# A change to a kernel

A Trainium2 kernel in raw Bass. Each change is traced through the code before it is run; then its result is given, and at the end why.

## The inputs

From the reference program:

~~~python
D_MODEL = 1024
BATCH = 1
SEQ = 128
DEPTH = 1
DEC_BATCH = 1
DEC_SEQ = 512
PAST_LEN = 128
GRID_W = 64
MLSTM_WIDTH = 1024
MLSTM_HEADS = 4
MLSTM_HEAD_DIM = MLSTM_WIDTH // MLSTM_HEADS
MLSTM_CHUNK = 64
S5_WIDTH = 512
S5_GROUP = 16
S5_GROUPS = S5_WIDTH // S5_GROUP
S5_STATE = 64
N_EXPERTS = 16
EXPERT_FF = 1536
CAPACITY_FACTOR = 2
N_DIRS = 2
N_MOD = 6
EPS = 1e-6
IN_SPLITS = [MLSTM_WIDTH, 2 * MLSTM_WIDTH, 3 * MLSTM_WIDTH, 4 * MLSTM_WIDTH,
             4 * MLSTM_WIDTH + 4 * MLSTM_HEADS,
             4 * MLSTM_WIDTH + 4 * MLSTM_HEADS + S5_WIDTH,
             4 * MLSTM_WIDTH + 4 * MLSTM_HEADS + S5_WIDTH + D_MODEL]
IN_COLS = 4 * MLSTM_WIDTH + 4 * MLSTM_HEADS + S5_WIDTH + 2 * D_MODEL
kernel_name = "hybrid_mlstm_s5_ec_diffusion_step"
~~~

The reference program's inputs, by name, type and shape:

~~~text
x_prompt: float32 [1, 128, 1024]
x_sample: float32 [1, 512, 1024]
state_mlstm_C: float32 [1, 1, 2, 4, 256, 256]
state_mlstm_n: float32 [1, 1, 2, 4, 256]
state_mlstm_m: float32 [1, 1, 2, 4]
state_s5_re: float32 [1, 1, 2, 32, 64]
state_s5_im: float32 [1, 1, 2, 32, 64]
c: float32 [1, 1024]
c_ctx: float32 [1024]
w_ada: float32 [1, 1024, 6144]
b_ada: float32 [1, 6144]
norm_mix: float32 [1, 1024]
norm_ffn: float32 [1, 1024]
w_in: float32 [1, 1024, 6672]
b_gate: float32 [1, 4, 4]
head_norm: float32 [1, 4, 256]
s5_a_re: float32 [1, 2, 32, 64]
s5_a_im: float32 [1, 2, 32, 64]
s5_log_dt: float32 [1, 2, 32]
s5_b_re: float32 [1, 32, 64, 16]
s5_b_im: float32 [1, 32, 64, 16]
s5_c_re: float32 [1, 2, 32, 16, 64]
s5_c_im: float32 [1, 2, 32, 16, 64]
s5_d: float32 [1, 512]
w_glu: float32 [1, 512, 512]
b_glu: float32 [1, 512]
w_pA: float32 [1, 1024, 1024]
w_pB: float32 [1, 512, 1024]
w_out: float32 [1, 1024, 1024]
w_router: float32 [1, 1024, 16]
b_router: float32 [1, 16]
w_e1: float32 [1, 16, 1024, 1536]
w_e3: float32 [1, 16, 1024, 1536]
w_e2: float32 [1, 16, 1536, 1024]
norm_final: float32 [1024]
~~~

## The kernel

This version passes the check below. Parts that the changes do not touch are left out, as marked.

~~~python
from contextlib import ExitStack
import numpy as np
import concourse.bass as bass
from concourse import mybir
F32 = mybir.dt.float32
F32R = mybir.dt.float32r
U32 = mybir.dt.uint32
I32 = mybir.dt.int32
ALU = mybir.AluOpType
ACT = mybir.ActivationFunctionType
AX = mybir.AxisListType
P = 128
D = 1024
KD = D // P
LAT, CTX = 512, 128
TOK = LAT + CTX
TH = TOK // 2
NT = TOK // P
H, DH = 4, 256
MW = H * DH
SW, GC, GN, SP_ = 512, 16, 32, 64
L = 8
JL, JC = LAT // L, CTX // L
J = JL + JC
NS_ = (JL + 1) + (JC + 1)
QG = 8
NQ = GN // QG
# ... lines 28 to 37 left out
C_U = C_G + 4 * H
C_GA = C_U + SW
C_GB = C_GA + D
# ... lines 41 to 47 left out
        self.eng, self.sem, self.n = eng, sem, 0
# ... lines 49 to 52 left out
def program(nc, ar, out):
    with ExitStack() as ctx:
        def sb(name, shape, dt=F32, stack=None):
            return (stack or ctx).enter_context(nc.sbuf_tensor(name, shape, dt))
        sems = {}
        def sem(name):
            if name not in sems:
                sems[name] = ctx.enter_context(nc.semaphore(name))
            return sems[name]
# ... lines 62 to 67 left out
        PS = [ctx.enter_context(nc.psum_tensor(f"bank{i}", [P, 512], F32)) for i in range(8)]
        par = sb("par", [P, PC_N])
        consts = sb("consts", [P, 3, P])
        ident, mask_f, mask_b = consts[:, 0, :], consts[:, 1, :], consts[:, 2, :]
# ... lines 72 to 74 left out
        xT = sb("xT", [P, KD, TOK])
        rsb = sb("rsb", [P, TOK])
# ... lines 77 to 79 left out
        hT = sb("hT", [P, KD, TOK])
        acts = ctx.enter_context(ExitStack())
        place = sb("place", [P, 3 * NRAW, 2048])
        W = place[:, 0:2 * NSLOT].rearrange("p (s x) n -> p s (x n)", x=2)
        spare = place[:, 2 * NSLOT:3 * NRAW].rearrange("p x n -> p (x n)")
        hbT = sb("hbT", [P, 4, TOK], F32, acts)
# ... lines 86 to 98 left out
        def piece(src, freed_by, value):
            plan.append((src, freed_by, value, (1 + len(plan) - CH_H) % NSLOT))
        for h in range(H):
            piece(ar["w_qk"][h], "qk_done", 5 * (h + 1))
# ... lines 103 to 115 stand in the diff
            piece(ar["w_out"][m], "parts_ready", ends[f"O{m}"])
        landed, before, per_slot, last_in = [], [], [0] * NSLOT, [None] * NSLOT
        for c, (_, _, _, slot) in enumerate(plan):
# ... lines 119 to 128 left out
        def load_weights(eng, upto):
            while issued[0] < min(upto, len(plan)):
                c = issued[0]
                if before[c] is not None:
                    eng.wait_ge(sem(plan[before[c]][1]), plan[before[c]][2])
                src, _, _, slot = plan[c]
                eng.dma_start(W[:, slot, 0:src.shape[1]], src).then_inc(sem(f"ring{slot}"), 16)
                issued[0] += 1
        def have_weights(eng, c):
# ... lines 138 to 155 stand in the diff
        def dve_ada(dve, c, bank):
            dve.wait_ge(sem("ada_turned"), c + 1)
            dve.tensor_tensor(modT[:, 4 * c:4 * c + 4, :], PS[bank][:, 0:8].rearrange("p (n s) -> p n s", s=2),
                              bc(par[:, PC_BADA + 4 * c:PC_BADA + 4 * c + 4].unsqueeze(2), [P, 4, 2]),
                              ALU.add).then_inc(sem("mod_in"), 1)
# ... lines 161 to 166 stand in the diff
                pe.wait_ge(sem("squares"), 8 * n + k + 1)
# ... lines 168 to 170 left out
        def act_square(act, n, k):
            if k >= 2:
                act.wait_ge(sem("squares_summed"), 8 * n + k - 1)
            act.activation(sq[:, k % 2, :], xT[:, k, :], ACT.Square).then_inc(sem("squares"), 1)
# ... lines 175 to 179 left out
        def act_rms(act, n, tmp):
            act.wait_ge(sem("inverse_mean"), n + 1)
            act.activation(rsb[:], tmp[:], ACT.Sqrt).then_inc(sem("rms"), 1)
        def dve_normalise(dve, n):
            dve.wait_ge(sem("rms"), n + 1)
            for k in range(KD):
                if k >= 2:
                    dve.wait_ge(sem("modulated"), 8 * n + k - 1)
                dve.tensor_tensor(sq[:, k % 2, :], xT[:, k, :], rsb[:], ALU.mult).then_inc(sem("normalised"), 1)
# ... lines 189 to 207 left out
        U = sb("U", [P, GN, J], F32, s5)
        CA = sb("CA", [P, 2, QG, L + 1, GC], F32, s5)
# ... lines 210 to 216 left out
        with ExitStack() as st:
# ... lines 218 to 226 left out
            def _(sp):
                sp.dma_start(par[:], ar["par"]).then_inc(sem("par_in"), 16)
                sp.dma_start(s5p[:], ar["s5p"]).then_inc(sem("s5p_in"), 16)
                load_weights(sp, 1)
                sp.dma_start(consts[:], ar["consts"]).then_inc(sem("consts_in"), 16)
                load_weights(sp, 2)
                sp.dma_start(xT[:], ar["xT"]).then_inc(sem("x_in"), 16)
                sp.dma_start(posT[:], ar["posT"]).then_inc(sem("x_in"), 16)
                load_weights(sp, 3)
                sp.dma_start(s5bc[:], ar["s5bc"]).then_inc(sem("s5bc_in"), 16)
                load_weights(sp, 4)
                sp.dma_start(s5d[:], ar["s5d"]).then_inc(sem("small_in"), 16)
                sp.dma_start(gpar[:], ar["gpar"]).then_inc(sem("small_in"), 16)
# ... lines 240 to 245 stand in the diff
                pool.memset(cs[:], 0.0).then_inc(sem("c_cleared"), 1)
# ... lines 247 to 260 left out
                for t in range(NT):
                    pool.dma_start(ar["moe"][t * P:(t + 1) * P, :], zero[:]).then_inc(sem("moe_zero"), 16)
# ... lines 263 to 281 left out
                    act.wait_ge(sem("x_pos"), k + 1)
# ... lines 283 to 288 left out
            def _(pe):
                pe.wait_ge(sem("c_silu"), 1)
                pe.wait_ge(sem("sel4_set"), 1)
                pe_ada(pe, 0, 0)
                pe_ada(pe, 1, 1)
                pe.wait_ge(sem("meanw_set"), 1)
                pe_mean_square(pe, 0)
                for c in (2, 3):
                    pe.wait_ge(sem("mod_in"), c - 1)
                    pe_ada(pe, c, c % 2)
            @block.vector
            def _(dve):
# ... lines 301 to 344 left out
                F, B = slice(0, SP_), slice(SP_, P)
# ... lines 346 to 365 left out
                    dve.tensor_tensor(xT[:, k, 0:LAT], xT[:, k, 0:LAT], posT[:, k], ALU.add).then_inc(sem("x_pos"), 1)
# ... lines 367 to 369 left out
                dve.wait_ge(sem("mod_in"), 4)
                dve_gain(dve, 0, PC_NMIX).then_inc(sem("gain_ready"), 1)
                dve_normalise(dve, 0)
        CB = W[:, 0, 0:2048].rearrange("p (r g x) -> p r g x", r=2, g=QG)
        CT = W[:, 0, 2048:4096].rearrange("p (r g x) -> p r g x", r=2, g=QG)
        t8 = hbT[:].rearrange("p a b -> p (a b)")[:, 0:2 * QG * (L + 1) * GC].rearrange("p (x g m) -> p x g m", x=2, g=QG)
        ud = ar["u"].rearrange("(m g c) (i j) -> m i c g j", m=4, c=GC, i=L)
        def turn_u(sp, m):
# ... lines 378 to 380 left out
            for i in range(L):
                sp.dma_start(U[GC * i:GC * i + GC, QG * m:QG * m + QG, :], ud[m, i]).then_inc(sem(f"u_in{m}"), 16)
        def coefficients_in(eng, p, q):
            g = slice(QG * q, QG * q + QG)
            s = [P, QG, L, GC]
            if q:
                eng.wait_ge(sem("cb_turned"), 4 * q)
# ... lines 388 to 396 left out
            eng.tensor_tensor(ci, ta, tb_, ALU.add).then_inc(sem("cb_ready"), 1)
            eng.wait_ge(sem("cb_ready"), q + 1)
        def coefficients_out(eng, p, q):
# ... lines 400 to 403 left out
            ta, tb_ = (t8[:, x].rearrange("p g (i c) -> p g i c", c=GC) for x in range(2))
# ... lines 405 to 411 stand in the diff
            p(eng.tensor_tensor(tb_, pi, br, ALU.mult))
            p(eng.tensor_tensor(CA[:, 1], ta, tb_, ALU.add))
            eng.tensor_scalar(CA[:, 1], CA[:, 1], -1.0, 1.0, ALU.mult, ALU.mult).then_inc(sem("ca_ready"), 1)
            eng.wait_ge(sem("ca_ready"), q + 1)
        with ExitStack() as st:
            g16 = sb("g16", [16, TOK], F32, st)
            G = W[0:H, 2, 0:4 * TOK].rearrange("h (g t) -> h g t", g=4)
# ... lines 419 to 427 left out
            def _(sp):
                sp.wait_ge(sem("gates_copied"), 2)
                for g in range(4):
                    sp.dma_start(G[:, g, :], g16[H * g:H * g + H, :]).then_inc(sem("gates_turned"), 16)
                for m in range(3):
                    turn_u(sp, m)
# ... lines 434 to 439 stand in the diff
            @block.tensor
# ... lines 441 to 519 left out
        with ExitStack() as st:
            n3 = 2 * QG * NS_
            Et, V, Z = (W[:, 2, x * n3:(x + 1) * n3].rearrange("p (r g n) -> p r g n", r=2, g=QG) for x in range(3))
            Xp = sq[:].rearrange("p a b -> p (a b)").rearrange("p (r g j) -> p r g j", r=2, g=QG)
            CAo = spare[:, 4096:6144].rearrange("p (r g x) -> p r g x", r=2, g=QG)
            bbz = sb("bbz", [P, 2, 2, QG, GC], F32, st)
            Kt = sb("Kt", [GC, QG, (2 * L - 1) * GC], F32, st)
# ... lines 527 to 531 left out
            F, B = slice(0, SP_), slice(SP_, P)
            block = st.enter_context(nc.Block())
            @block.sync
            def _(sp):
# ... lines 536 to 540 left out
                for q in range(NQ):
# ... lines 542 to 544 left out
                    for i in range(L):
                        sp.dma_start(T[GC * i:GC * i + GC, :, :],
                                     Kt[:, :, (L - 1 - i) * GC:(2 * L - 1 - i) * GC]).then_inc(sem("toeplitz_in"), 16)
                    load_weights(sp, CH_A + 2 * q + 3)
                sp.wait_ge(sem("xfin_ready"), NQ)
# ... lines 550 to 597 stand in the diff
                    pe.wait_ge(sem("toeplitz_in"), 128 * (q + 1))
                    if q:
                        pe.wait_ge(sem("z_copied"), 2 * q)
                    for g in range(QG):
                        dst = PS[g // 4][0:J, (g % 4) * P:(g % 4 + 1) * P]
                        pe.matmul(dst, U[:, QG * q + g, :], T[:, g, :], start=True, stop=False)
                        for r in range(2):
# ... lines 605 to 650 stand in the diff
                    for r in range(2):
                        dst = CAo[:, r].rearrange("p g (i c) -> p g i c", c=GC)
# ... lines 653 to 669 stand in the diff
                v = chain(dve, "dve")
                cx = slice(JL + 1, NS_)
                v(dve.memset(bbz[:], 0.0))
# ... lines 673 to 679 stand in the diff
                    ins.then_inc(sem("bbz_ready"), 1)
# ... lines 681 to 706 left out
                    dve.wait_ge(sem("lags_copied"), 4 * q + 4)
# ... lines 708 to 711 left out
                    dve.wait_ge(sem("v_copied"), 4 * q + 4)
# ... lines 713 to 738 left out
                    ins.then_inc(sem("xp_copied"), 1)
# ... lines 740 to 743 left out
        with ExitStack() as st:
            zT = sb("zT", [P, 4, TOK], F32, st)
            gz = sb("gz", [P, 4, TOK], F32, st)
            sg = sb("sg", [P, 2, TOK], F32, st)
# ... lines 748 to 750 left out
            def _(sp):
                sp.dma_start(wgl[:].rearrange("p k n -> p (k n)"), ar["w_glu"]).then_inc(sem("wglu_in"), 16)
                load_weights(sp, CH_H + NSLOT)
# ... lines 754 to 773 left out
            def _(act):
                act.wait_ge(sem("z_in"), 8)
                for m in range(4):
                    act.activation(gz[:, m, :], zT[:, m, :], ACT.Gelu_apprx_tanh).then_inc(sem("gelu"), 1)
                for m in range(4):
                    act.wait_ge(sem("glu_done"), m + 1)
                    if m >= 2:
                        act.wait_ge(sem("hb_ready"), m - 1)
                    b = par[:, PC_BGLU + m:PC_BGLU + m + 1]
                    act.activation(sg[:, m % 2, 0:LAT], PS[4 + m % 2][:, :], ACT.Sigmoid, bias=b)
                    act.activation(sg[:, m % 2, LAT:TOK], PS[6 + m % 2][:, 0:CTX], ACT.Sigmoid,
                                   bias=b).then_inc(sem("glu_sig"), 1)
            @block.vector
            def _(dve):
                for b in range(8):
                    dve.wait_ge(sem("z_turned"), b + 1)
                    dst = zT[:, b // 2, :].rearrange("p (j i) -> p i j", i=L)[:, 4 * (b % 2):4 * (b % 2) + 4, :]
                    dve.tensor_copy(dst, PS[b % 4][:, 0:4 * J].rearrange("p (i j) -> p i j", i=4)
                                    ).then_inc(sem("z_in"), 1)
                dve.wait_ge(sem("gelu"), 4)
                for m in range(4):
                    dve.wait_ge(sem("glu_sig"), m + 1)
                    dve.tensor_tensor(hbT[:, m, :], gz[:, m, :], sg[:, m % 2, :], ALU.mult).then_inc(sem("hb_ready"), 1)
        s5.close()
        haT = spare[:, 0:KD * TOK].rearrange("p (k t) -> p k t", k=KD)
        with ExitStack() as st:
            qk = sb("qk", [P, 2, 4, TOK], F32, st)
# ... lines 801 to 822 left out
            def _(sp):
                for h in range(H):
                    if h:
                        sp.wait_ge(sem("pv_done"), 10 * h)
                    for d in range(2):
                        sp.dma_start(C0[:, 2 * d:2 * d + 2, :], Cn[h, d]).then_inc(sem("c0_in"), 16)
                    load_weights(sp, CH_H + 2 * h + 4)
                load_weights(sp, CH_M + NSLOT)
            @block.gpsimd
            def _(pool):
                for h in range(H):
# ... lines 834 to 839 stand in the diff
                def proj_wait(u):
# ... lines 841 to 942 left out
                for h in range(H):
# ... lines 944 to 952 stand in the diff
                a = chain(act, "act")
# ... lines 954 to 965 left out
                def out_vo(h):
                    for t in range(NT):
# ... lines 968 to 970 left out
                        act.activation(og[:, h % 2, t, :], PS[u % 2][:, DH:2 * DH],
                                       ACT.Sigmoid).then_inc(sem("proj_copied"), 1)
                def decays(h):
                    act.wait_ge(sem("negmd_ready"), h + 1)
                    for s in range(NT):
                        for d in range(2):
                            col = colT[:, s, d, h:h + 1]
                            if s == 4:
                                act.activation(Pm[:, d, PW - CTX:PW], negMd[:, d, LAT:TOK], ACT.Exp, bias=col)
                                at = TOK - 1 if d == 0 else LAT
# ... lines 981 to 999 left out
                def finish(h):
# ... lines 1001 to 1011 left out
                    for n in range(4):
                        act.wait_ge(sem("c_done"), 4 * h + n + 1)
                        act.activation(Co[:, n, :], PS[6 + n % 2][:, 0:DH + 1], ACT.Copy).then_inc(sem("co_ready"), 1)
                out_qk(0)
                out_vo(0)
                for h in range(H):
# ... lines 1018 to 1026 stand in the diff
                v = chain(dve, "dve")
                def weigh(h):
# ... lines 1029 to 1080 left out
                dve.tensor_copy(selH[:], bc(ident[0:H, 0:H].unsqueeze(2), [H, H, P])).then_inc(sem("sel_ready"), 1)
# ... lines 1082 to 1087 left out
        for e in range(E + 1):
            for name in ("w1", "w3"):
                moe_pieces += [(name, e, c) for c in range(4) if e < E]
            moe_pieces += [("w2", e - 1, c) for c in range(4) if e]
        piece_at = {x: n for n, x in enumerate(moe_pieces)}
        flat = place[:].rearrange("p x n -> p (x n)")
        SLOTS = (4096, 12288, 15360, 8192, 0)
        ring_tail = []
        def ring(n):
            s = n % NR
            if s < len(SLOTS):
                return flat[:, SLOTS[s]:SLOTS[s] + PIECE]
            return ring_tail[0][:, s - len(SLOTS), :]
        def load_piece(sp, n):
            name, e, c = moe_pieces[n]
# ... lines 1103 to 1109 stand in the diff
            a_h = sb("a_h", [P, RING, TOK], F32R, st)
            a_l = sb("a_l", [P, RING, TOK], F32R, st)
            w_h = sb("w_h", [P, RING, 512], F32R, st)
# ... lines 1113 to 1120 stand in the diff
            def after_step(n, kinds, leave):
                if n >= AHEAD:
                    kind, m, k = steps[n - AHEAD]
                    if kind in kinds and ends[kind + str(m)] == n - AHEAD + 1:
                        leave(kind, m)
            block = st.enter_context(nc.Block())
# ... lines 1127 to 1132 stand in the diff
                    load_piece(sp, n)
                sp.wait_ge(sem("parts_ready"), ends["O0"])
                load_piece(sp, 3)
                sp.wait_ge(sem("parts_ready"), ends["O1"])
                load_piece(sp, 4)
            @block.tensor
            def _(pe):
                for n, (kind, m, k) in enumerate(steps):
                    _, _, _, width, j0 = operands(n)
                    pe.wait_ge(sem("parts_ready"), n + 1)
                    for j in range(width // P):
# ... lines 1144 to 1155 stand in the diff
                                               stop=(i == 2 and n + 1 == ends[kind + str(m)]))
                    mm.then_inc(sem("step_done"), 1)
# ... lines 1158 to 1160 left out
                for k in range(KD):
                    pe.wait_ge(sem("modulated"), 8 + k + 1)
                    pe.matmul(PS[2][0:E, :], wr[:, k, :], hT[:, k, 0:LAT], start=(k == 0), stop=(k == 7))
                    mm = pe.matmul(PS[3][0:E, 0:CTX], wr[:, k, :], hT[:, k, LAT:TOK], start=(k == 0), stop=(k == 7))
# ... lines 1165 to 1177 stand in the diff
                    if kind == "O":
                        act.wait_ge(sem("mg_ready"), k // 2 + 1)
                    if n >= RING:
# ... lines 1181 to 1187 stand in the diff
                act_rms(act, 1, tmp)
                act_modulate(act, 1, hT)
            @block.vector
            def _(dve):
                v = chain(dve, "dve")
# ... lines 1193 to 1209 stand in the diff
                            ins = dve.tensor_tensor(x, x, tm[:, b % 2, :], ALU.add)
                            if b == 3:
                                ins.then_inc(sem("mg_ready"), 1)
                                dve.wait_ge(sem("mg_ready"), m + 1)
# ... lines 1214 to 1219 stand in the diff
                            dve.scalar_tensor_tensor(x[:, 0:TH], PS[2 * j][:, 0:TH], g[:, 0:1], x[:, 0:TH],
# ... lines 1221 to 1225 left out
                for n in range(len(steps)):
# ... lines 1227 to 1229 left out
                    dve.tensor_tensor(w_l[:, n % RING, 0:width], w_raw, w_h[:, n % RING, 0:width].bitcast(F32),
                                      ALU.subtract).then_inc(sem("parts_ready"), 1)
# ... lines 1232 to 1254 left out
            def _(sp):
                for n in range(5, 8):
                    load_piece(sp, n)
                sp.wait_ge(sem("h2_out"), 16 * NT)
                for n in range(8, AHEAD_MOE):
                    load_piece(sp, n)
            @block.gpsimd
            def _(pool):
                for t in range(NT):
                    pool.wait_ge(sem("htok_ready"), t + 1)
                    pool.dma_start(ar["h2"][t * P:(t + 1) * P, :], token_rows(t)).then_inc(sem("h2_out"), 16)
                pool.wait_ge(sem("h2_out"), 16 * NT)
# ... lines 1267 to 1288 left out
            def _(act):
                act.wait_ge(sem("lg_shifted"), 1)
                act.activation(lg[:], lg[:], ACT.Exp).then_inc(sem("lg_exp"), 1)
                for t in range(NT):
                    act.wait_ge(sem("h2_turned"), t + 1)
                    for x in range(2):
                        ins = act.activation(token_rows(t)[:, x * 512:(x + 1) * 512], PS[1 + 2 * (t % 2) + x][:, :],
                                             ACT.Copy)
                    ins.then_inc(sem("htok_ready"), 1)
# ... lines 1298 to 1333 left out
        with ExitStack() as st:
# ... lines 1335 to 1343 left out
            def _(sp):
                for n in range(AHEAD_MOE, len(moe_pieces)):
                    sp.wait_ge(sem("piece_used"), n - NR + 1)
                    load_piece(sp, n)
# ... lines 1348 to 1373 left out
            def _(pe):
# ... lines 1375 to 1406 left out
                def down(e):
# ... lines 1408 to 1412 left out
                    for c in range(4):
# ... lines 1414 to 1416 left out
                        for b in range(3):
                            for j in range(NJ):
                                for g in range(NG):
                                    mm = pe.matmul(PS[6 + j // 2][TJ * g:TJ * g + TJ, 256 * (j % 2):256 * (j % 2) + 256],
# ... lines 1421 to 1423 left out
                                                   skip_group_check=True)
# ... lines 1425 to 1500 left out
            def _(sp):
                for t in range(NT):
                    sp.dma_start(mt[:, t, :], ar["moe"][t * P:(t + 1) * P, :]).then_inc(sem("mt_in"), 16)
                for k in range(KD):
                    sp.wait_ge(sem("y_done"), k + 1)
                    sp.dma_start(out["yT"][:, k, :], yT[:, k, :]).then_inc(sem("yT_out"), 16)
                sp.wait_ge(sem("yT_out"), 16 * KD)
            @block.tensor
            def _(pe):
                pe.wait_ge(sem("mt_in"), 16 * NT)
                for k in range(KD):
                    if k >= 3:
                        pe.wait_ge(sem("x3_ready"), k - 2)
                    for t in range(NT):
                        dst = PS[k % 3][:, t * P:(t + 1) * P] if t < 4 else PS[3 + k % 3][:, 0:CTX]
                        mm = pe.transpose(dst, mt[:, t, k * P:(k + 1) * P], ident)
                    mm.then_inc(sem("moe_turned"), 1)
                pe_mean_square(pe, 2)
            @block.scalar
            def _(act):
                for k in range(KD):
                    act.wait_ge(sem("x3_ready"), k + 1)
                    act_square(act, 2, k)
                act_rms(act, 2, tmp)
# ... lines 1525 to 1547 left out
def _rows_of(w):
    return np.ascontiguousarray(w.reshape(-1, P, w.shape[1]).transpose(1, 0, 2)).reshape(P, -1)
def kernel(**inputs):
# ... lines 1551 to 1557 left out
    arrays = {}
# ... lines 1559 to 1577 left out
    w_in, w_out, w_pA, w_pB = i["w_in"][0], i["w_out"][0], i["w_pA"][0], i["w_pB"][0]
    arrays["w_ada"] = np.stack([_rows_of(i["w_ada"][0][:, c:c + 512]) for c in range(0, 6 * D, 512)])
    arrays["w_u"] = _rows_of(w_in[:, C_U:C_U + SW])
    arrays["w_g"] = _rows_of(w_in[:, C_G:C_G + 16])
# ... lines 1582 to 1588 stand in the diff
    arrays["w_glu"] = _rows_of(i["w_glu"][0])
    arrays["w_router"] = _rows_of(i["w_router"][0])
    for n, k, w in (("w_e1", 2, FF), ("w_e3", 2, FF), ("w_e2", 3, D)):
        arrays[n] = i[n][0].reshape(E, 4, k, P, w).transpose(0, 1, 3, 2, 4).reshape(E, 4, P, k * w)
    arrays = {k: np.ascontiguousarray(a) for k, a in arrays.items()}
    nc = bacc.Bacc("TRN2", target_bir_lowering=False, num_devices=1)
# ... lines 1595 to 1600 stand in the diff
    out = {k: nc.dram_tensor("out_" + k, s, F32, kind="ExternalOutput").ap() for k, s in shapes.items()}
# ... lines 1602 to 1609 left out
~~~

## The check

Each version is built for the chip and then run in the instruction-level simulator with its race detector on. The run must end, and the outputs must be finite and agree with the reference within bounds. A version can fail by a data race, a semaphore race, a deadlock, NaN or inf, wrong values, a read of memory that it has not written, or a refusal by the build. The simulator fills memory that was never written with NaN and refuses most reads of bytes that still belong to an earlier tile. The race detector takes semaphore waits and drains, with what follows from them, as order. Queue order serves between TensorE's matmuls and transposes, except in the row-tile case below; on another engine it does not order a compute instruction's write after an earlier compute instruction's read, whatever the distance. It also counts as data races, when nothing orders them, two engines on one PSUM bank and 32-partition quadrant, reads included; two matmuls from different row tiles of one tiling mode into one bank and quadrant; and two Pool instructions in which different Q7 cores both read or both write the same 16 partitions, the cores being counted from each operand's start partition. A wait on an engine's compute instruction covers its earlier compute instructions. Most reads of SBUF or PSUM bytes last written under another tensor's name are refused, padding included.

## Change 1, to the kernel above

~~~diff
--- before.py
+++ after.py
@@ -103,13 +103,12 @@
             piece(ar["w_vo"][h], "vo_done", NT * (h + 1))
         steps = []
         for m in range(4):
-            steps += [("G", m, k) for k in range(8)] + [("A", m, k) for k in range(8)] + [("B", m, k) for k in range(4)]
+            steps += [("A", m, k) for k in range(8)] + [("B", m, k) for k in range(4)]
         for m in range(2):
             steps += [("O", m, k) for k in range(8)]
         ends = {kind + str(m): n + 1 for n, (kind, m, k) in enumerate(steps)}
         CH_M = len(plan)
         for m in range(4):
-            piece(ar["w_gate"][m], "parts_ready", ends[f"G{m}"])
             piece(ar["w_pAB"][m], "parts_ready", ends[f"B{m}"])
         CH_O = len(plan)
         for m in range(2):
@@ -138,18 +137,22 @@
             eng.wait_ge(sem(f"ring{plan[c][3]}"), landed[c])
         def ada_at(c):
             return c if c < 4 else CH_A + c - 4
-        def pe_ada(pe, c, bank):
+        def pe_ada_rows(pe, c, bank):
             have_weights(pe, ada_at(c))
             for k in range(KD):
                 g = 32 * (k % 4)
                 mm = pe.matmul(PS[bank][g:g + 32, :], cs[:, k, :], wslot(ada_at(c))[:, k, :], start=(k < 4),
                                stop=(k >= 4))
             mm.then_inc(sem("ada_done"), 1)
+        def pe_ada_turn(pe, c, bank):
             pe.wait_ge(sem("ada_row"), c + 1)
             for n in range(4):
                 mm = pe.matmul(PS[bank][:, 2 * n:2 * n + 2], adar[:, c % 2, n * P:(n + 1) * P], sel4[:],
                                start=True, stop=True)
             mm.then_inc(sem("ada_turned"), 1)
+        def pe_ada(pe, c, bank):
+            pe_ada_rows(pe, c, bank)
+            pe_ada_turn(pe, c, bank)
         def act_ada(act, c, bank):
             act.wait_ge(sem("ada_done"), c + 1)
             act.activation(adar[:, c % 2, :], PS[bank][:, :], ACT.Copy).then_inc(sem("ada_row"), 1)
@@ -161,6 +164,33 @@
         def dve_gain(dve, n, pc):
             return dve.scalar_tensor_tensor(gain[:, n], modT[:, 24 * n + 8:24 * n + 16, :], 1.0,
                                             bc(par[:, pc:pc + 8].unsqueeze(2), [P, KD, 2]), ALU.add, ALU.mult)
+        NU = 16
+        NU_S5 = 13
+        gw = xT[:].rearrange("p k t -> p (k t)")[:, 0:4096].rearrange("p (s k n) -> p s k n", s=2, k=KD)
+        gstage = [xT[:].rearrange("p k t -> p (k t)")[:, 4096:4096 + TOK], rsb[:]]
+        def load_gate(pool, half):
+            pool.dma_start(gw[:, half % 2].rearrange("p k n -> p (k n)"), ar["w_gate"][half]
+                           ).then_inc(sem(f"gate_w{half % 2}"), 16)
+        def pe_gate(pe, u, banks):
+            pe.wait_ge(sem(f"gate_w{u // 2 % 2}"), 16 * (u // 4 + 1))
+            if u:
+                pe.wait_ge(sem("gate_sig"), u)
+            for k in range(KD):
+                w = gw[:, u // 2 % 2, k, (u % 2) * P:(u % 2 + 1) * P]
+                pe.matmul(PS[banks[0]][:, :], w, hT[:, k, 0:LAT], start=(k == 0), stop=(k == 7))
+                mm = pe.matmul(PS[banks[1]][:, 0:CTX], w, hT[:, k, LAT:TOK], start=(k == 0), stop=(k == 7))
+            mm.then_inc(sem("gate_done"), 1)
+        def act_gate(act, u, banks, stage):
+            act.wait_ge(sem("gate_done"), u + 1)
+            if u >= 2:
+                act.wait_ge(sem("gate_out"), 16 * (u - 1))
+            act.activation(stage[:, 0:LAT], PS[banks[0]][:, :], ACT.Sigmoid)
+            act.activation(stage[:, LAT:TOK], PS[banks[1]][:, 0:CTX], ACT.Sigmoid).then_inc(sem("gate_sig"), 1)
+        def store_gate(pool, u, stage):
+            pool.wait_ge(sem("gate_sig"), u + 1)
+            pool.dma_start(ar["gates"][u], stage).then_inc(sem("gate_out"), 16)
+            if u % 2 and u // 2 + 2 < NU // 2:
+                load_gate(pool, u // 2 + 2)
         MS = {0: (6, 7), 1: (0, 1), 2: (6, 7)}
         def pe_mean_square(pe, n):
             for k in range(KD):
@@ -240,6 +270,8 @@
                 sp.dma_start(gbias[:], ar["gbias"]).then_inc(sem("small_in"), 16)
                 sp.dma_start(wg[:].rearrange("p k n -> p (k n)"), ar["w_g"]).then_inc(sem("small_in"), 16)
                 load_weights(sp, CH_U + 1)
+                sp.wait_ge(sem("x_pos"), KD)
+                sp.dma_start(ar["xpos"], xT[:]).then_inc(sem("xpos_out"), 16)
                 sp.wait_ge(sem("small_in"), 64)
             @block.gpsimd
             def _(pool):
@@ -405,7 +437,7 @@
             eng.tensor_tensor(ta, pr, br, ALU.mult)
             p(eng.tensor_tensor(tb_, pi, bi, ALU.mult))
             if q:
-                eng.wait_ge(sem("s5_lag_done"), 4 * q)
+                eng.wait_ge(sem("s5_lag_done"), q)
                 eng.wait_ge(sem("cao_ready"), q)
             p(eng.tensor_tensor(CA[:, 0], ta, tb_, ALU.subtract))
             eng.tensor_tensor(ta, pr, bi, ALU.mult)
@@ -434,6 +466,9 @@
                 load_weights(sp, CH_A + 1)
             @block.gpsimd
             def _(pool):
+                pool.wait_ge(sem("xpos_out"), 16)
+                for half in range(2):
+                    load_gate(pool, half)
                 p = chain(pool, "pool")
                 coefficients_in(pool, p, 0)
                 coefficients_out(pool, p, 0)
@@ -550,48 +585,53 @@
                 for r in range(2):
                     sp.dma_start(out["s5"][r], xfin[:, r, :]).then_inc(sem("s5_out"), 16)
                 sp.wait_ge(sem("s5_out"), 32)
+            @block.gpsimd
+            def _(pool):
+                for u in range(NU_S5):
+                    store_gate(pool, u, gstage[u % 2])
             @block.tensor
             def _(pe):
-                def additions(q):
-                    pe.wait_ge(sem("cb_ready"), q + 1)
-                    pe.wait_ge(sem(f"u_in{q}"), 16 * L)
-                    if q:
-                        pe.wait_ge(sem("v_copied"), 4 * q)
-                    for r in range(2):
-                        for g in range(QG):
-                            mm = pe.transpose(PS[2 + 2 * r + g // 4][:, (g % 4) * P:(g % 4 + 1) * P], CB[:, r, g, :],
-                                              ident)
-                            if g % 4 == 3:
-                                mm.then_inc(sem("cb_turned"), 1)
-                    for r in range(2):
-                        for g in range(QG):
-                            if g % 4 == 0:
-                                pe.wait_ge(sem("ct_copied"), 4 * q + 2 * r + g // 4 + 1)
-                            mm = pe.matmul(PS[2 + 2 * r + g // 4][:, (g % 4) * J:(g % 4 + 1) * J], CT[:, r, g, :],
-                                           U[:, QG * q + g, :], start=True, stop=True)
-                            if g % 4 == 3:
-                                mm.then_inc(sem("s5_v_done"), 1)
+                gates = iter(range(NU_S5))
+                def turn_cb(q, r):
+                    if r == 0:
+                        pe.wait_ge(sem("cb_ready"), q + 1)
+                        if q:
+                            pe.wait_ge(sem("v_copied"), 4 * q)
+                    else:
+                        pe.wait_ge(sem("ct_copied"), 4 * q + 2)
+                    for g in range(QG):
+                        mm = pe.transpose(PS[2 + g // 4][:, (g % 4) * P:(g % 4 + 1) * P], CB[:, r, g, :], ident)
+                        if g % 4 == 3:
+                            mm.then_inc(sem("cb_turned"), 1)
+                def additions(q, r):
+                    if r == 0:
+                        pe.wait_ge(sem(f"u_in{q}"), 16 * L)
+                        pe.wait_ge(sem("ct_copied"), 4 * q + 4)
+                    else:
+                        pe.wait_ge(sem("v_copied"), 4 * q + 2)
+                    for g in range(QG):
+                        mm = pe.matmul(PS[2 + g // 4][:, (g % 4) * J:(g % 4 + 1) * J], CT[:, r, g, :],
+                                       U[:, QG * q + g, :], start=True, stop=True)
+                        if g % 4 == 3:
+                            mm.then_inc(sem("s5_v_done"), 1)
                 def lags(q):
                     pe.wait_ge(sem("ca_ready"), q + 1)
                     pe.wait_ge(sem("bbz_ready"), q + 1)
                     if q:
-                        pe.wait_ge(sem("mod_in"), 4 + 2 * q)
+                        pe.wait_ge(sem("lags_copied"), 4 * q)
                     FW, BW = (L - 1) * GC, 0
-                    for g in range(QG):
-                        n = 4 * q + g // 2
-                        bank = 6 + n % 2
-                        if g % 2 == 0 and n >= 2:
-                            pe.wait_ge(sem("lags_copied"), n - 1)
-                        o = (g % 2) * (2 * L - 1) * GC
+                    for s in range(2):
+                        o = s * (2 * L - 1) * GC
                         k = 0
                         for d, (at, m0) in enumerate(((FW, 0), (BW, 1))):
                             for r in range(2):
-                                mm = pe.matmul(PS[bank][0:GC, o + at:o + at + P], bbz[:, d, r, g, :],
-                                               CA[:, r, g, m0:m0 + L, :], start=(k == 0 and g % 2 == 0), stop=(k == 3),
-                                               skip_group_check=True)
+                                for x in range(4):
+                                    g = 4 * s + x
+                                    mm = pe.matmul(PS[6][32 * x:32 * x + GC, o + at:o + at + P], bbz[:, d, r, g, :],
+                                                   CA[:, r, g, m0:m0 + L, :], start=(k == 0 and s == 0),
+                                                   stop=(k == 3), skip_group_check=True)
                                 k += 1
-                        if g % 2 == 1:
-                            mm.then_inc(sem("s5_lag_done"), 1)
+                    mm.then_inc(sem("s5_lag_done"), 1)
                 def outputs(q):
                     pe.wait_ge(sem("xp_copied"), q + 1)
                     pe.wait_ge(sem("cao_ready"), q + 1)
@@ -605,46 +645,73 @@
                             mm = pe.matmul(dst, Xp[:, r, g, :], CAo[:, r, g, :], start=False, stop=(r == 1))
                         if g % 4 == 3:
                             mm.then_inc(sem("s5_y_done"), 1)
-                additions(0)
+                def gate():
+                    pe_gate(pe, next(gates), (4, 5))
+                turn_cb(0, 0)
+                turn_cb(0, 1)
+                gate()
+                additions(0, 0)
                 for q in range(NQ):
                     lags(q)
+                    if q:
+                        pe_ada_turn(pe, 3 + 2 * q, 7)
+                    else:
+                        additions(0, 1)
+                    gate()
+                    pe.wait_ge(sem("mod_in"), 4 + 2 * q)
+                    pe_ada_rows(pe, 4 + 2 * q, 7)
+                    gate()
                     if q + 1 < NQ:
-                        additions(q + 1)
-                    pe.wait_ge(sem("lags_copied"), 4 * q + 4)
-                    pe_ada(pe, 4 + 2 * q, 7)
+                        turn_cb(q + 1, 0)
+                    pe_ada_turn(pe, 4 + 2 * q, 7)
+                    if q + 1 < NQ:
+                        turn_cb(q + 1, 1)
+                    gate()
+                    if q + 1 < NQ:
+                        additions(q + 1, 0)
                     outputs(q)
+                    if q + 1 < NQ:
+                        additions(q + 1, 1)
                     pe.wait_ge(sem("mod_in"), 5 + 2 * q)
-                    pe_ada(pe, 5 + 2 * q, 7)
+                    pe_ada_rows(pe, 5 + 2 * q, 7)
+                pe_ada_turn(pe, 11, 7)
             @block.scalar
             def _(act):
-                def turned_coefficients(q):
-                    for b in range(4):
-                        act.wait_ge(sem("cb_turned"), 4 * q + b + 1)
-                        act.activation(CT[:, b // 2, 4 * (b % 2):4 * (b % 2) + 4, :].rearrange("p g j -> p (g j)"),
+                gates = iter(range(NU_S5))
+                def gate():
+                    u = next(gates)
+                    act_gate(act, u, (4, 5), gstage[u % 2])
+                def turned_coefficients(q, r):
+                    for b in range(2):
+                        act.wait_ge(sem("cb_turned"), 4 * q + 2 * r + b + 1)
+                        act.activation(CT[:, r, 4 * b:4 * b + 4, :].rearrange("p g j -> p (g j)"),
                                        PS[2 + b][:], ACT.Copy).then_inc(sem("ct_copied"), 1)
-                def additions(q):
+                def additions(q, r):
+                    if q and r == 0:
+                        act.wait_ge(sem("xp_copied"), q)
+                    for b in range(2):
+                        act.wait_ge(sem("s5_v_done"), 4 * q + 2 * r + b + 1)
+                        src = PS[2 + b][:, 0:4 * J].rearrange("p (g j) -> p g j", g=4)
+                        gg = slice(4 * b, 4 * b + 4)
+                        act.activation(V[F, r, gg, 1:JL + 1], src[F, :, 0:JL], ACT.Copy)
+                        act.activation(V[F, r, gg, JL + 2:NS_], src[F, :, JL:J], ACT.Copy)
+                        act.activation(V[B, r, gg, 1:JL + 1], src[B, :, 0:JL][:, :, ::-1], ACT.Copy)
+                        act.activation(V[B, r, gg, JL + 2:NS_], src[B, :, JL:J][:, :, ::-1],
+                                       ACT.Copy).then_inc(sem("v_copied"), 1)
+                turned_coefficients(0, 0)
+                turned_coefficients(0, 1)
+                gate()
+                additions(0, 0)
+                for q in range(NQ):
+                    act.wait_ge(sem("s5_lag_done"), q + 1)
                     if q:
-                        act.wait_ge(sem("xp_copied"), q)
-                    for r in range(2):
-                        for b in range(2):
-                            act.wait_ge(sem("s5_v_done"), 4 * q + 2 * r + b + 1)
-                            src = PS[2 + 2 * r + b][:, 0:4 * J].rearrange("p (g j) -> p g j", g=4)
-                            gg = slice(4 * b, 4 * b + 4)
-                            act.activation(V[F, r, gg, 1:JL + 1], src[F, :, 0:JL], ACT.Copy)
-                            act.activation(V[F, r, gg, JL + 2:NS_], src[F, :, JL:J], ACT.Copy)
-                            act.activation(V[B, r, gg, 1:JL + 1], src[B, :, 0:JL][:, :, ::-1], ACT.Copy)
-                            act.activation(V[B, r, gg, JL + 2:NS_], src[B, :, JL:J][:, :, ::-1],
-                                           ACT.Copy).then_inc(sem("v_copied"), 1)
-                turned_coefficients(0)
-                additions(0)
-                for q in range(NQ):
-                    for b in range(4):
-                        act.wait_ge(sem("s5_lag_done"), 4 * q + b + 1)
-                        if q and b == 0:
-                            act.wait_ge(sem("toeplitz_in"), 128 * q)
-                        act.activation(Kt[:, 2 * b:2 * b + 2, :].rearrange("p g x -> p (g x)"),
-                                       PS[6 + b % 2][0:GC, 0:2 * (2 * L - 1) * GC],
+                        act.wait_ge(sem("toeplitz_in"), 128 * q)
+                    for x in range(4):
+                        act.activation(Kt[:, x:QG:4, :],
+                                       PS[6][32 * x:32 * x + GC, 0:2 * (2 * L - 1) * GC].rearrange("p (s n) -> p s n", s=2),
                                        ACT.Copy).then_inc(sem("lags_copied"), 1)
+                    if q == 0:
+                        additions(0, 1)
                     act.wait_ge(sem("ca_ready"), q + 1)
                     if q:
                         act.wait_ge(sem("s5_y_done"), 2 * q)
@@ -653,17 +720,23 @@
                         act.activation(dst[F], CA[F, r, :, 1:L + 1, :], ACT.Copy)
                         ins = act.activation(dst[B], CA[B, r, :, 0:L, :], ACT.Copy)
                     ins.then_inc(sem("cao_ready"), 1)
+                    gate()
+                    act_ada(act, 4 + 2 * q, 7)
+                    gate()
                     if q + 1 < NQ:
-                        turned_coefficients(q + 1)
-                    act_ada(act, 4 + 2 * q, 7)
+                        turned_coefficients(q + 1, 0)
+                        turned_coefficients(q + 1, 1)
+                    gate()
                     if q + 1 < NQ:
-                        additions(q + 1)
+                        additions(q + 1, 0)
                     for b in range(2):
                         act.wait_ge(sem("s5_y_done"), 2 * q + b + 1)
                         c0 = (QG * q + 4 * b) * GC
                         act.activation(zC[:, :, c0:c0 + 4 * GC].rearrange("p i (g c) -> p g i c", c=GC),
                                        PS[b][0:J, :].rearrange("p (g i c) -> p g i c", g=4, i=L),
                                        ACT.Copy).then_inc(sem("z_copied"), 1)
+                    if q + 1 < NQ:
+                        additions(q + 1, 1)
                     act_ada(act, 5 + 2 * q, 7)
             @block.vector
             def _(dve):
@@ -673,7 +746,7 @@
                 for q in range(NQ):
                     g = slice(QG * q, QG * q + QG)
                     if q:
-                        dve.wait_ge(sem("s5_lag_done"), 4 * q)
+                        dve.wait_ge(sem("s5_lag_done"), q)
                     for d, own in enumerate((F, B)):
                         for r in range(2):
                             ins = dve.tensor_copy(bbz[own, d, r], bb[own, r, g, :])
@@ -834,6 +907,9 @@
                     pool.wait_ge(sem("co_ready"), 4 * (h + 1))
                     for d in range(2):
                         pool.dma_start(Cout[h, d], Co[:, 2 * d:2 * d + 2, :]).then_inc(sem("c_out"), 16)
+                    if h == H - 2:
+                        for u in range(NU_S5, NU):
+                            store_gate(pool, u, qk[:, 0, u % 2, :])
                 pool.wait_ge(sem("c_out"), 32 * H)
             @block.tensor
             def _(pe):
@@ -944,9 +1020,14 @@
                     scores(h)
                     if h + 1 < H:
                         proj_qk(h + 1)
+                    else:
+                        for u in range(NU_S5, NU - 1):
+                            pe_gate(pe, u, (u % 2, 2))
                     values(h)
                     if h + 1 < H:
                         proj_vo(h + 1)
+                    else:
+                        pe_gate(pe, NU - 1, ((NU - 1) % 2, 2))
                     turn(h)
             @block.scalar
             def _(act):
@@ -1018,9 +1099,14 @@
                     decays(h)
                     if h + 1 < H:
                         out_qk(h + 1)
+                    else:
+                        for u in range(NU_S5, NU - 1):
+                            act_gate(act, u, (u % 2, 2), qk[:, 0, u % 2, :])
                     inter(h)
                     if h + 1 < H:
                         out_vo(h + 1)
+                    else:
+                        act_gate(act, NU - 1, ((NU - 1) % 2, 2), qk[:, 0, (NU - 1) % 2, :])
                     finish(h)
             @block.vector
             def _(dve):
@@ -1103,7 +1189,7 @@
             sp.dma_start(ring(n), ar["w_e" + name[1]][e, c]).then_inc(sem(f"piece_in{n % NR}"), 16)
         with ExitStack() as st:
             mg = sb("mg", [P, KD, TOK], F32, st)
-            sg = sb("sg2", [P, 4, TOK], F32, st)
+            sg = hT[:].rearrange("p (m j) t -> p m j t", m=2)
             tm = sb("tm", [P, 2, TH], F32, st)
             tmp = sb("tmp6", [P, TOK], F32, st)
             AHEAD, RING = 2, 3
@@ -1113,8 +1199,8 @@
             w_l = sb("w_l", [P, RING, 512], F32R, st)
             def operands(n):
                 kind, m, k = steps[n]
-                act_of = {"G": hT, "A": haT, "B": hbT, "O": mg}[kind]
-                c = CH_O + m if kind == "O" else CH_M + 2 * m + (0 if kind == "G" else 1)
+                act_of = {"A": haT, "B": hbT, "O": mg}[kind]
+                c = CH_O + m if kind == "O" else CH_M + m
                 if kind in "AB":
                     return act_of[:, k, :], c, wslot_AB(c, kind)[:, k, :], 256, 0 if kind == "A" else 2
                 return act_of[:, k, :], c, wslot(c)[:, k, :], 512, 0
@@ -1127,6 +1213,17 @@
             @block.sync
             def _(sp):
                 sp.dma_start(wr[:].rearrange("p k e -> p (k e)"), ar["w_router"]).then_inc(sem("wr_in"), 16)
+                sp.wait_ge(sem("gate_out"), 16 * NU)
+                def load_sigmoids(m):
+                    sp.dma_start(sg[:, m % 2], ar["gates"][4 * m:4 * m + 4].rearrange("j p t -> p j t")
+                                 ).then_inc(sem(f"sg_in{m % 2}"), 16)
+                for m in range(2):
+                    load_sigmoids(m)
+                sp.dma_start(xT[:], ar["xpos"]).then_inc(sem("xpos_in"), 16)
+                for m in range(2, 4):
+                    load_weights(sp, CH_M + m + 2)
+                    sp.wait_ge(sem("branch_used"), 8 * (m - 1))
+                    load_sigmoids(m)
                 load_weights(sp, len(plan))
                 sp.wait_ge(sem("parts_ready"), ends["B3"])
                 for n in range(3):
@@ -1144,12 +1241,10 @@
                         for x in range(2):
                             bank = 2 * (j0 + j) + x
                             if k == 0:
-                                if kind in "AB":
-                                    pe.wait_ge(sem("gate_sig"), 8 * m + bank + 1)
-                                elif kind == "O" and m:
+                                if kind == "O" and m:
                                     pe.wait_ge(sem("x2_ready"), j + 1)
                                 elif m or kind == "O":
-                                    pe.wait_ge(sem("branch_used"), 8 * (m - 1 if kind == "G" else 3) + bank + 1)
+                                    pe.wait_ge(sem("branch_used"), 8 * (3 if kind == "O" else m - 1) + bank + 1)
                             for i, (wp, ap) in enumerate(((w_h, a_h), (w_h, a_l), (w_l, a_h))):
                                 mm = pe.matmul(PS[bank][:, 0:TH], wp[:, n % RING, j * P:(j + 1) * P],
                                                ap[:, n % RING, x * TH:(x + 1) * TH], start=(k == 0 and i == 0),
@@ -1165,13 +1260,6 @@
                 mm.then_inc(sem("logits_done"), 1)
             @block.scalar
             def _(act):
-                def sigmoids(kind, m):
-                    act.wait_ge(sem("step_done"), ends[kind + str(m)])
-                    if m:
-                        act.wait_ge(sem("branch_used"), 8 * m)
-                    for b in range(8):
-                        act.activation(sg[:, b // 2, (b % 2) * TH:(b % 2 + 1) * TH], PS[b][:, 0:TH],
-                                       ACT.Sigmoid).then_inc(sem("gate_sig"), 1)
                 for n, (kind, m, k) in enumerate(steps):
                     a_raw, c, w_raw, width, _ = operands(n)
                     have_weights(act, c)
@@ -1181,7 +1269,6 @@
                         act.wait_ge(sem("step_done"), n - RING + 1)
                     act.activation(a_h[:, n % RING, :], a_raw, ACT.Copy)
                     act.activation(w_h[:, n % RING, 0:width], w_raw, ACT.Copy).then_inc(sem("high_ready"), 1)
-                    after_step(n, "G", sigmoids)
                 for k in range(KD):
                     act.wait_ge(sem("x2_ready"), k + 1)
                     act_square(act, 1, k)
@@ -1193,17 +1280,16 @@
                 def leave(kind, m):
                     dve.wait_ge(sem("step_done"), ends[kind + str(m)])
                     if kind == "A":
-                        dve.wait_ge(sem("gate_sig"), 8 * m + 4)
+                        dve.wait_ge(sem(f"sg_in{m % 2}"), 16 * (m // 2 + 1))
                         for b in range(4):
                             t = slice((b % 2) * TH, (b % 2 + 1) * TH)
-                            dve.tensor_tensor(mg[:, 2 * m + b // 2, t], sg[:, b // 2, t], PS[b][:, 0:TH],
+                            dve.tensor_tensor(mg[:, 2 * m + b // 2, t], sg[:, m % 2, b // 2, t], PS[b][:, 0:TH],
                                               ALU.mult).then_inc(sem("branch_used"), 1)
                     elif kind == "B":
-                        dve.wait_ge(sem("gate_sig"), 8 * m + 8)
                         for b in range(4):
                             t = slice((b % 2) * TH, (b % 2 + 1) * TH)
                             dve.wait_ge(sem("order_dve"), v.n)
-                            dve.tensor_tensor(tm[:, b % 2, :], sg[:, 2 + b // 2, t], PS[4 + b][:, 0:TH],
+                            dve.tensor_tensor(tm[:, b % 2, :], sg[:, m % 2, 2 + b // 2, t], PS[4 + b][:, 0:TH],
                                               ALU.mult).then_inc(sem("branch_used"), 1)
                             dve.wait_ge(sem("branch_used"), 8 * m + 4 + b + 1)
                             x = mg[:, 2 * m + b // 2, t]
@@ -1214,6 +1300,7 @@
                             else:
                                 v(ins)
                     else:
+                        dve.wait_ge(sem("xpos_in"), 16)
                         for j in range(4):
                             x = xT[:, 4 * m + j, :]
                             g = modT[:, 16 + 4 * m + j, :]
@@ -1582,7 +1669,8 @@
     side = lambda a, b, n, m: np.concatenate([w_in[:, a + n * m:a + n * m + n], w_in[:, b + n * m:b + n * m + n]], 1)
     arrays["w_qk"] = np.stack([_rows_of(side(C_Q, C_K, DH, h)) for h in range(H)])
     arrays["w_vo"] = np.stack([_rows_of(side(C_V, C_O, DH, h)) for h in range(H)])
-    arrays["w_gate"] = np.stack([_rows_of(side(C_GA, C_GB, 256, m)) for m in range(4)])
+    arrays["w_gate"] = np.stack([_rows_of(w_in[:, c + 256 * m:c + 256 * m + 256]) for m in range(4)
+                                 for c in (C_GA, C_GB)])
     arrays["w_pAB"] = np.stack([np.concatenate([_rows_of(w[:, c:c + 256]) for w in (w_pA, w_pB)], 1)
                                 for c in range(0, D, 256)])
     arrays["w_out"] = np.stack([_rows_of(w_out[:, c:c + 512]) for c in range(0, D, 512)])
@@ -1595,6 +1683,8 @@
     ar = {k: nc.dram_tensor(k + "_dram", a.shape, mybir.dt.from_np(a.dtype), kind="ExternalInput").ap()
           for k, a in arrays.items()}
     ar["moe"] = nc.dram_tensor("moe_dram", (TOK, D), F32, kind="Internal").ap()
+    ar["xpos"] = nc.dram_tensor("xpos_dram", (P, KD, TOK), F32, kind="Internal").ap()
+    ar["gates"] = nc.dram_tensor("gates_dram", (16, P, TOK), F32, kind="Internal").ap()
     ar["u"] = nc.dram_tensor("u_dram", (SW, TOK), F32, kind="Internal").ap()
     ar["h2"] = nc.dram_tensor("h2_dram", (TOK, D), F32, kind="Internal").ap()
     shapes = {"yT": (P, KD, TOK), "Cn": (2, H, DH, DH + 1), "m": (2, H), "s5": (2, P, GN)}
~~~

### Trace

1. Hunks in order.
- Steps and plan: "G" steps and `w_gate` pieces go; `CH_M` now has four pieces.
- `pe_ada` splits into `pe_ada_rows` and `pe_ada_turn`.
- Gate helpers: `gw` over xT, `gstage` over xT and `rsb`; semaphores `gate_w0/1`, `gate_done`, `gate_sig`, `gate_out`.
- First block: SP stores xT to `xpos`.
- `coefficients_out` and DVE: `s5_lag_done` waited as `q` instead of `4 * q`.
- Gates block: pool loads halves 0 and 1.
- S5 block: pool stores; PE and ACT reordered; lags in bank 6 only, gates in banks 4 and 5, additions in banks 2 and 3, ada in bank 7.
- Head block: units 13 to 15 through `qk[:, 0]`.
- Output block: `sg` over hT, `sg_in0/1`, `xpos_in`; the sigmoids are loaded by SP.
- Host: `w_gate` in eight halves; new DRAM tensors `xpos` and `gates`.

2. Layout of the gates. Half `2m` holds GA columns and `2m+1` holds GB, 256 columns each, so one row is 8*256 = 2048, as `gw[:, s]` holds. Unit u = 4m + 2*(A or B) + j. `ar["gates"][4 * m:4 * m + 4]` gives A units at 0 and 1 and B units at 2 and 3. The DVE reads `sg[:, m % 2, b // 2, t]` and `2 + b // 2`. These indices match. xT flat is 5120 per partition: `gw` takes 0 to 4096 and `gstage[0]` 4096 to 4736, disjoint.

3. Is xT saved before it is overwritten? SP waits `x_pos` at KD, which follows the DVE adds; the pool waits `xpos_out` 16 before `load_gate`. The other readers of xT and `rsb`, the first normalisation among them, are in the earlier block. The reload follows `gate_out` at 16*16 and the DVE waits `xpos_in` before the "O" update. That is ordered.

4. Weight slots. `pe_gate` waits `gate_w{u // 2 % 2}` at `16 * (u // 4 + 1)`: u=0 slot 0 at 16, u=2 slot 1 at 16, u=4 slot 0 at 32, u=15 slot 1 at 64. Half 2 is issued after unit 1's `gate_sig` reaches 2, and so after PE waited for half 0 and finished both its units. Only one load per semaphore is in flight, so a count cannot be filled by the wrong load.

5. Lags. For s=0, FW covers columns 112 to 240 and BW covers 0 to 128; for s=1 both shift by 240, ending at 480 of 512. Each x writes its own quadrant 32x. `start` is set once per quadrant, at k=0 and s=0. The Trainium skill's PSUM page states that `first_mm` clears the bank over the written quadrants and that later matmuls overwrite where the bit is clear. So s=1 overwrites and then adds correctly. ACT's `Kt[:, x:QG:4, :]` takes groups x and x+4, which is g = 4s + x. PE returns to bank 6 only at `lags_copied` 4q. Sound.

6. Coefficients and additions. `turn_cb` increments twice per r, four per q, so `coefficients_in`'s `4 * q` still holds. For q=0 both turns run, CT is copied, then `additions(0, 0)`, then r=1 after `v_copied` 2. For r=1 of `turn_cb`, `ct_copied` at 4q+2 frees banks 2 and 3. ACT follows the same sequence. `additions(q+1, 0)` waits `xp_copied` q+1 before V is rewritten. Counts agree for q=3, where the q+1 calls drop out.

7. Ada. For q=0, `mod_in` 4 already holds, then rows(4), ACT copy, turn(4), `mod_in` 5, rows(5). turn(5) now follows `lags(1)`, which waits `bbz_ready` 2. Could the DVE wait for `ada_turned` 6 before it builds `bbz` for q=1? The place of `dve_ada(5 + 2q)` is in left-out lines. At the end of the iteration it would hang; after `bbz` in the next one it would not. This stays open and carries no verdict.

8. Gate banks and counts. Per q three gates, plus one before: 1 + 12 = 13 = `NU_S5`. PE and ACT both draw 13. `pe_gate` waits `gate_sig` u before rewriting banks 4 and 5. Unit 13 onward uses `(u % 2, 2)`; the neighbours' waits on those banks lie partly in left-out lines.

9. The staging buffers. ACT writes `gstage[u % 2]` for unit u after `act.wait_ge(sem("gate_out"), 16 * (u - 1))`. The intent is that store u-2 has read the stage. Which stores can have been issued by then? The pool's `store_gate(u)` waits only `gate_sig` at u+1, then issues and goes on; it never waits `gate_out`. Take u=2:
- ACT finishes unit 0, `gate_sig` = 1; the pool issues store 0, which adds 16 to `gate_out`.
- ACT finishes unit 1 with no wait on `gate_out`, `gate_sig` = 2; the pool issues store 1, also adding 16 to `gate_out`.
- ACT reaches unit 2 and waits `gate_out` >= 16.

Stores 0 and 1 can both be in flight, and both raise the one semaphore. Does anything order store 1's increment after store 0's? The pool issues both on one queue, but the Trainium skill's DMA page says that two DMAs through the same engine are not ordered, and that when two in flight share one semaphore a wait can pass on the later one's increments before the earlier has landed. It asks for one semaphore per in-flight slot. So `gate_out` >= 16 can be met by store 1 while store 0 still reads `gstage[0]`, which ACT then overwrites.

10. Does another wait close it? Before unit 2, ACT waits `gate_done` 3. PE's unit 2 waits `gate_w1` 16 and `gate_sig` 2; neither follows store 0. `load_gate(2)` follows the issue of store 1 but not the completion of store 0. At u=7 the wait is 96 with stores 5 and 6 both possibly open; the same shape is there again at u=15, waiting 224 with stores 13 and 14. The gate weights and `sg_in` have a semaphore per slot, so the same question closes there; for `gate_out` it does not.

11. The output block. SP waits all 256 of `gate_out`, a total, which is safe. `sg_in{m % 2}` waits 16*(m // 2 + 1); the reload for m=2 follows `branch_used` 8 and for m=3 follows 16, after the DVE's reads of that slot. `sg` keeps hT's name, and the "G" reader of hT is gone. PE's first "A" and "B" steps for m wait `branch_used` 8(m-1)+bank+1, which is right for banks 0 to 7.

12. Weighing. The certain finding is the shared `gate_out`: the wait at u=2, in the first S5 iteration, can be met by either of two unordered DMA increments. The data race on `gstage[0]` follows from that same wait. The possible hang of step 7 rests on unseen lines and would come later, at q=1. The forecast is a report of a semaphore race on `gate_out`.

Verdict before the run: it fails with a semaphore race (chance of passing: 13 in 100).

### Result

The version failed with a semaphore race.

~~~text
SemaphoreRace: Activation (I-1618) waits for semaphore $163 gate_out >= 16, which can be met by Pool (I-781) (incremented it to 16) and also by Pool (I-783) (incremented it to 32): on hardware the wait may pass after either.
~~~

## Trying a fix

Step 9 found it: Pool I-781 and I-783 are stores 0 and 1, either able to meet Activation I-1618's `gate_out` >= 16. Each stage needs its own semaphore. The head block's Pool, which has no wait of its own for stores 14 and 15, likely must drain both before `qk` is released.

~~~diff
--- before.py
+++ after.py
@@ -184,10 +184,10 @@
             act.wait_ge(sem("gate_done"), u + 1)
             if u >= 2:
-                act.wait_ge(sem("gate_out"), 16 * (u - 1))
+                act.wait_ge(sem(f"gate_out{u % 2}"), 16 * (u // 2))
             act.activation(stage[:, 0:LAT], PS[banks[0]][:, :], ACT.Sigmoid)
             act.activation(stage[:, LAT:TOK], PS[banks[1]][:, 0:CTX], ACT.Sigmoid).then_inc(sem("gate_sig"), 1)
         def store_gate(pool, u, stage):
             pool.wait_ge(sem("gate_sig"), u + 1)
-            pool.dma_start(ar["gates"][u], stage).then_inc(sem("gate_out"), 16)
+            pool.dma_start(ar["gates"][u], stage).then_inc(sem(f"gate_out{u % 2}"), 16)
             if u % 2 and u // 2 + 2 < NU // 2:
                 load_gate(pool, u // 2 + 2)
@@ -912,4 +912,6 @@
                             store_gate(pool, u, qk[:, 0, u % 2, :])
                 pool.wait_ge(sem("c_out"), 32 * H)
+                for x in range(2):
+                    pool.wait_ge(sem(f"gate_out{x}"), 16 * (NU // 2))
             @block.tensor
             def _(pe):
@@ -1214,5 +1216,6 @@
             def _(sp):
                 sp.dma_start(wr[:].rearrange("p k e -> p (k e)"), ar["w_router"]).then_inc(sem("wr_in"), 16)
-                sp.wait_ge(sem("gate_out"), 16 * NU)
+                for x in range(2):
+                    sp.wait_ge(sem(f"gate_out{x}"), 16 * (NU // 2))
                 def load_sigmoids(m):
                     sp.dma_start(sg[:, m % 2], ar["gates"][4 * m:4 * m + 4].rearrange("j p t -> p j t")
~~~

Unit u waits its own stage's semaphore at 16 * (u // 2), exactly stores u-2, u-4 and so on; store u follows that wait through `gate_sig`. Both totals end at 128, so neither final wait can hang on a count. One more semaphore is used. The remaining risk is a fault hidden so far, chiefly the left-out place of `dve_ada` from step 7 and bank use in the head block. Chance of passing: 76 in 100.

The patched version failed with a data race.

~~~text
RaceCondition: Single-core race (core 0)
WRITE(place) without proper synchronization with prior op READ(place) which is Activation instruction #531, but this WRITE is only synchronized with Activation instructions through #529. The current op is SDMA packets on HWDGE queue of SP (qSPDynamicHW) engines 0,1,2,3,4,5,6,7,8,9,10,11,12,13,14,15 (#128 on engine 0).
Prior Instruction I-5738 : ACT Activation out=[dt.float32r@w_h_set:[[1536, 128], [1, 512]]] in=[dt.float32@place_set+4096:[[18432, 128], [1, 512]], 0, 1, 0] func=ActivationFunctionType.Copy  update:S[high_ready]++1
Current Instruction I-4420 :  SP DMACopy wait:S[parts_ready]>=48 out=[dt.float32@place_set+4096:[[18432, 128], [1, 3072]]] in=[dt.float32@w_e1_dram_set:[[3072, 128], [1, 3072]]] queue=qSPDynamicHW mode=Copy oob_is_err=True cce_op=AluOpType.bypass single_packet=False ant_dge_precooked=True  update:S[piece_in0]+=16
~~~

### A second try, on top of the first

The run shows the first fault gone; it had hidden another. SP's I-4420 writes `w_e1` at offset 4096 of `place` after `parts_ready` >= 48, that is `ends["B3"]`, while ACT's I-5738 reads weights there. The expert ring's order rests on the old plan. Dropping the four `w_gate` pieces moves `CH_O` from CH_H + 16 to CH_H + 12. By (1 + c - CH_H) % 3 the pieces of B3, O0 and O1 used slots 1, 2, 0 and now use 0, 1, 2, at offsets 0, 4096, 8192. `SLOTS` must follow: piece 0 at 0, piece 3 at 4096 after O0, piece 4 at 8192 after O1. Pieces 1 and 2 stay over `haT`. Reordering `SLOTS` also mends pieces 3 and 4; shifting the plan's slots by one would disturb `Et`.

~~~diff
--- before.py
+++ after.py
@@ -1180,5 +1180,5 @@
         piece_at = {x: n for n, x in enumerate(moe_pieces)}
         flat = place[:].rearrange("p x n -> p (x n)")
-        SLOTS = (4096, 12288, 15360, 8192, 0)
+        SLOTS = (0, 12288, 15360, 4096, 8192)
         ring_tail = []
         def ring(n):
~~~

Each expert piece now lands in the region whose last reader its `parts_ready` wait covers: 48 for slot 0 and `haT`, 56 for slot 1, 64 for slot 2. The set of five offsets is unchanged, so nothing beside the ring is newly covered, and later code reaches the pieces through `ring(n)`. The risk left is a left-out line that names one of these offsets itself, or a fault in the rest of the output block. Chance of passing: 87 in 100.

The patched version passed the check.

The run confirms that both reported faults are gone; the patched version was not run on a chip. Reordering `SLOTS` cures the second and gives up nothing. The second try's "also mends pieces 3 and 4" is wrong about piece 4: its old offset 0 is slot 0, last read for "B3", and its wait for `ends["O1"]` covered that. Only pieces 0 and 3 were unprotected. The first try's "must drain both" in the head block is unproven: SP waits for the same totals. "% 3" and `CH_O` as `CH_H` + 12 rest on left-out lines. Waiting for `ends["O0"]` before piece 0 would mend only that piece.

## Why change 1 failed

The Trainium skill's DMA page decides the first fault: a DMA's 16 increments come from engines that finish independently. With stores 0 and 1 both open, one engine may add for both while another has added for neither, so a count of 16 does not show that store 0 is complete. Within one ring store 1's increment does come after store 0's reads, but nothing orders this across engines. Before the change there were no gate stores; the sigmoids stayed in `sg`, guarded by `gate_sig` and `branch_used`.

A chip could be harmed (not run): ACT may overwrite `gstage[0]` while store 0 still reads it, putting wrong gates in DRAM.

The second fault's rule: a wait protects a buffer only while it covers that buffer's last reader.

The trace in hindsight. Steps 9 and 10 decided the first fault, and they hold: no other wait closes the gap at unit 2. The trace never weighed `SLOTS`, which the change left as it was although four weight pieces fewer move the pieces of "B3" and "O" to other slots. The second run showed that fault, which the first had hidden. Comparing each `load_piece` offset with the readers that its `parts_ready` wait covers would have found it.

Step 7's hang at q=1 and step 8's doubt over banks rested on left-out lines. The patched version leaves those orders as they were and passed, so the check finds no hang or bank conflict there.

To carry over. When a change makes several DMA stores from alternating buffers raise one semaphore and guards buffer reuse by a partial count, list which stores can be open at that wait; if a later one can supply part of the count and no other wait covers the earlier store, the earlier buffer is unprotected. When a change adds pieces to a rotating plan or removes them, recount which slot each later wait frees.
